# A change to a kernel

A Trainium2 kernel in raw Bass. Each change is traced through the code before it is run; then its result is given, and at the end why.

## The inputs

From the reference program:

~~~python
D_MODEL = 1024
BATCH = 1
SEQ = 1024
DEPTH = 1
D_LRU = 1024
LRU_HEADS = 16
LRU_BW = D_LRU // LRU_HEADS
RG_C = 8.0
CONV_K = 4
D_SSD = 1024
SSD_HEAD_DIM = 64
SSD_HEADS = D_SSD // SSD_HEAD_DIM
SSD_GROUPS = 4
SSD_STATE = 128
SSD_CHUNK = 128
SSD_CONV_DIM = D_SSD + 2 * SSD_GROUPS * SSD_STATE
D_MIX = D_LRU + D_SSD
IN_COLS = 2 * D_LRU + D_SSD + SSD_CONV_DIM + SSD_HEADS
MOE_GROUPS = 4
EXPERTS_PER_GROUP = 8
N_EXPERTS = MOE_GROUPS * EXPERTS_PER_GROUP
TOP_K = 2
D_EXPERT = 512
MOE_BLOCK = 128
EPS = 1e-6
kernel_name = "hybrid_rglru_ssd_hmoe_trunk"
~~~

The reference program's inputs, by name, type and shape:

~~~text
x: float32 [1, 1024, 1024]
norm_mix: float32 [1, 1024]
w_in: float32 [1, 1024, 5136]
lru_conv_w: float32 [1, 4, 1024]
lru_conv_b: float32 [1, 1024]
lru_wa: float32 [1, 16, 64, 64]
lru_ba: float32 [1, 16, 64]
lru_wx: float32 [1, 16, 64, 64]
lru_bx: float32 [1, 16, 64]
lru_lambda: float32 [1, 1024]
lru_norm: float32 [1, 1024]
ssd_conv_w: float32 [1, 4, 2048]
ssd_conv_b: float32 [1, 2048]
ssd_dt_bias: float32 [1, 16]
ssd_a_log: float32 [1, 16]
ssd_d: float32 [1, 16]
ssd_norm: float32 [1, 1024]
w_out: float32 [1, 2048, 1024]
norm_ffn: float32 [1, 1024]
w_coarse: float32 [1, 1024, 4]
b_coarse: float32 [1, 4]
w_fine: float32 [1, 4, 1024, 8]
b_fine: float32 [1, 4, 8]
w_gate: float32 [1, 32, 1024, 512]
w_up: float32 [1, 32, 1024, 512]
w_down: float32 [1, 32, 512, 1024]
final_norm: float32 [1024]
~~~

## The kernel

This version passes the check below. Parts that the changes do not touch are left out, as marked.

~~~python
from contextlib import ExitStack
import numpy as np
import concourse.bass as bass
from concourse import mybir
F32 = mybir.dt.float32
F32R = mybir.dt.float32r
I32 = mybir.dt.int32
ALU = mybir.AluOpType
ACT = mybir.ActivationFunctionType
AX_X = mybir.AxisListType.X
P = 128
D = 1024
SEQ = 1024
KT = D // P
TT = SEQ // P
NH = 16
HD = 64
NG = 4
CONV_K = 4
MG, EG = 4, 8
NE = MG * EG
DE = 512
# ... lines 23 to 32 left out
N_GR = 2 * len(TILES)
# ... lines 34 to 36 left out
NR = MG + NE
MAX_OVER = 15
NBLK = NE + MAX_OVER
NS_BLK = NE - 1
CH = KT + DE // P
KD = DE // P
HL = 6
GU_AT, DN_AT = KT - CH, KT
FINAL_AT = NS_BLK * CH + GU_AT
# ... lines 46 to 48 left out
for _n, _s in PV_SIZES.items():
    PV[_n] = sum(PV_SIZES[m] for m in list(PV_SIZES)[:list(PV_SIZES).index(_n)])
NPV = sum(PV_SIZES.values())
class Steps:
    def __init__(self, eng, sem):
        self.eng, self.sem, self.done, self.turn = eng, sem, 0, None
    def link(self, ins):
        ins.then_inc(self.sem, 1)
        self.done += 1
        self.eng.wait_ge(self.sem, self.done if self.turn is None else self.turn + self.done)
    def begin(self, i, per):
        self.turn, self.first, self.per = i * per, self.done, per
    def end(self, trips):
        assert self.done - self.first == self.per, (self.done - self.first, self.per)
        self.turn, self.done = None, self.first + trips * self.per
def link(eng, ins, sem, value):
    ins.then_inc(sem, 1)
    eng.wait_ge(sem, value)
# ... lines 67 to 69 left out
def overflow_blocks(eng, n_over, body):
    def some(lo, hi):
        with eng.Fori(lo, hi) as o:
            with eng.If(n_over > o):
                body(o)
    some(0, 3)
    with eng.If(n_over > 3):
        some(3, MAX_OVER)
def build(nc, a):
    with ExitStack() as ctx:
        def sb(name, shape, dt=F32):
            return ctx.enter_context(nc.sbuf_tensor(name, shape, dt))
        def sem(name):
            return ctx.enter_context(nc.semaphore(name))
        def dram(name, shape):
            return nc.dram_tensor(name, shape, F32).ap()
# ... lines 86 to 91 stand in the diff
        pv = sb("pv", [P, NPV])
        ident = sb("ident", [P, P])
        ones = sb("ones", [P, P])
        prep = sb("prep", [P, 4, 8])
        eps = sb("eps", [P, 2])
        stat = sb("stat", [P, 8, 16])
        cst = sb("cst", [P, 128 + 16 + 8 + 128])
        tri = sb("tri", [P, P])
        tab_i = sb("tab_i", [P, 2, NBLK], I32)
# ... lines 101 to 107 stand in the diff
            return stack.enter_context(nc.sbuf_tensor(name, shape, dt))
        XBX = hold(mixer, "XBX", [P, KT, SEQ])
        XBB = hold(mixer, "XBB", [P, KT, SEQ])
        XH = hold(mixer, "XH", [P, KT, SEQ], F32R)
        XL = hold(mixer, "XL", [P, KT, SEQ], F32R)
        T = hold(mixer, "T", [P, 8 * D])
        raw = hold(mixer, "raw", [P, RAW, GR])
# ... lines 115 to 130 left out
        xall = T[:, :].rearrange("p (t n) -> p t n", n=D)
        STATE, XW, XDT = (area(1024 * k, D) for k in range(3))
        BT, SM = area(3072, NG, P), area(3584, NG, P)
        LQ = [area(4096 + 1024 * q, KT, P) for q in range(2)]
        EAB, ACCL = area(6144, KT, P), area(7168, D)
        HRT = [area(1024 * s, D) for s in (0, 1, 3, 2, 4, 5, 6, 7)]
        area = area_of(M)
        TR, AA, TI, A2 = (area(1024 * k, D) for k in range(4))
        HRR = [area(4096 + 1024 * k, D) for k in range(2)]
# ... lines 140 to 142 left out
        H2, H2T = [area(0, D), area(1024, D)], area(2048, KT, P)
# ... lines 144 to 165 left out
        X2 = sb("X2", [P, TT, D])
        ring_dn = sb("ring_dn", [P, KD, D])
        split_b = sb("split_b", [P, 4, D], F32R)
        XB, YB, SGH = sb("XB", [P, D]), sb("YB", [P, D]), sb("SGH", [P, 2 * DE])
# ... lines 170 to 173 left out
        late = sb("late", [P, 8, D])
        XBS = [XB[:, :], late[:, 7, :]]
        ring_gu = sb("ring_gu", [P, KT, D])
# ... lines 177 to 184 left out
        nrow = stay[:, 2624:2624 + 2 * D + NR]
# ... lines 186 to 190 left out
        par_done, ones_ready, dg_ready, nm_mm = sems(
# ... lines 192 to 194 left out
        vr_ready, vt_mm, acs_mm, row_mm, sp_arg, sp_exp, dt_ready, scr_out = sems(
# ... lines 196 to 199 left out
        z_act, z_out, tap_u, u_ready, wblk_in, gt_mm, gate_act = sems(
# ... lines 201 to 216 left out
        pass_mm, last_mm, evac, x2_done, ss_mm, devo = sems(
            "pass_mm", "last_mm", "evac", "x2_done", "ss_mm", "devo")
# ... lines 219 to 223 left out
            def tile(*dims):
                n = int(np.prod(dims))
                t = region[:, at[0]:at[0] + n]
                at[0] += n
                assert at[0] <= region.shape[1]
                if len(dims) == 2:
                    return t.rearrange("p (a b) -> p a b", b=dims[1])
                if len(dims) == 3:
                    return t.rearrange("p (a b c) -> p a b c", b=dims[1], c=dims[2])
                return t
# ... lines 234 to 238 left out
        r_pos4, r_oh, r_pm = tile(MG), tile(MG), tile(4)
        r_fo, r_f, r_f2, r_pos8, r_o = tile(MG, EG), tile(EG), tile(EG), tile(EG), tile(EG)
        r_sum, r_pre = [tile(NE), tile(NE)], [tile(NE), tile(NE)]
        r_hit = tile(2, NE)
        tile = tiles_of(ring_gu[:, KT - 1, :])
        r_A = [tile(2, P), tile(2, P)]
        r_B = [tile(2, 2, NE), tile(2, 2, NE)]
        tile = tiles_of(late[:, 0:7, :].rearrange("p a n -> p (a n)"))
        r_exp, r_gw, r_w1 = tile(TT * (MG + 1)), tile(TT), tile(TT)
        r_tmp = tile(TT, 2, NE)
        r_cnt, r_nov, r_oinc, r_ost = tile(NE), tile(NE), tile(NE), tile(NE)
# ... lines 250 to 255 stand in the diff
            "rt_arg", "rt_exp", "rk_in", "rk_mm", "cnt_mm", "ab_in", "tab_used", "tab_ready")
        rank_bank = lambda t: 2 if t < TT - 1 else 0
        ov_in, ov_mm, ov_ready, xb_zero = sems("ov_in", "ov_mm", "ov_ready", "xb_zero")
        wch_in = [sem(f"wch_in{j}") for j in range(CH)]
        xb_in = [sem("xb_in0"), sem("xb_in1")]
        hi_made, lo_made, ch_used, xb_mm, xt_hi, xt_lo, sg_act, hid_ready = map(
            sem, ("hi_made", "lo_made", "ch_used", "xb_mm", "xt_hi", "xt_lo", "sg_act",
# ... lines 263 to 272 stand in the diff
        def param(name, i):
            return pv[:, PV[name] + i:PV[name] + i + 1]
        def xb(j):
            return XBX[:, j, :] if j < KT else XBB[:, j - KT, :]
        def chunk_of(c):
            return slice(c * P, (c + 1) * P)
        s3 = lambda t, n=P: t.rearrange("p (a n) -> p a n", n=n)
# ... lines 280 to 283 left out
        def _(sp):
            def x_tile(t):
                sp.dma_start(xall[:, t, :], a["x"][t]).then_inc(x_in[t], 16)
            def granule(at):
                if at < N_GR:
# ... lines 289 to 291 left out
                    source = a["win"][row]
                else:
                    source = a["wout"][at - N_GR]
                sp.dma_start(raw[:, at % RAW, :], source).then_inc(g_in[at % RAW], 16)
# ... lines 296 to 299 left out
            sp.dma_start(ident[:, :], a["ident"]).then_inc(const_in, 16)
# ... lines 301 to 319 left out
            for at in range(first_next):
                after(at)
                if at == 13:
                    sp.wait_ge(sp_exp, 5)
                    for rows, to in ((ACS, acs_d), (EA, ea_d)):
                        sp.dma_start(to.rearrange("c r l -> r c l"),
                                     rows.rearrange("r (c l) -> r c l", l=P)
                                     ).then_inc(scr_out, 16)
                if at == 20:
                    sp.wait_ge(scr_out, 32)
# ... lines 330 to 338 left out
            for i in range(KT):
# ... lines 340 to 349 left out
                if i < Z_LAST:
                    sp.wait_ge(z_act, i + 1)
                    sp.dma_start(z_d[i], TI).then_inc(z_out, 16)
# ... lines 353 to 358 left out
                if i >= Z_LAST:
                    sp.wait_ge(z_act, i + 1)
                    sp.dma_start(z_d[i], TI).then_inc(z_out, 16)
# ... lines 362 to 375 left out
            sp.wait_ge(z_out, 16 * 7)
# ... lines 377 to 388 left out
            for m in range(N_W):
# ... lines 390 to 394 left out
                for t in range(m - 2, m - 1) if 2 <= m < 7 else range(5, TT) if m == 7 else ():
                    sp.wait_ge(sqs, t + 1)
                    sp.wait_ge(ysl_done, t + 1)
                    sp.dma_start(X2[:, t, :], a["x"][t]).then_inc(x_in[t], 16)
                if m == 18:
                    sp.wait_ge(ss_mm, 2)
                    sp.wait_ge(yll_done, 8)
                    sp.dma_start(wr, a["wr"]).then_inc(late_in, 16)
                    sp.dma_start(nrow, a["nrow"].partition_broadcast(P)).then_inc(late_in, 16)
            sp.wait_ge(pass_mm, 16)
# ... lines 405 to 410 stand in the diff
            for j in range(KT, CH):
                sp.dma_start(ring[j], a["moe"][j]).then_inc(wch_in[j], 16)
            sp.wait_ge(tab_ready, 1)
            sp.wait_ge(xb_in[0], 16)
            sp.dma_start(ring[KT - 1], a["moe"][KT - 1]).then_inc(wch_in[KT - 1], 16)
            def load(j, e):
                sp.dma_start(ring[j], a["moe"][bass.ds(e * CH + j, 1)].rearrange(
                    "a p n -> p (a n)")).then_inc(wch_in[j], 16)
            for j in range(KT):
                sp.wait_ge(lo_made, j + 1)
                sp.dma_start(ring[j], a["moe"][CH + j]).then_inc(wch_in[j], 16)
            def block_loads(b, e, before):
                for j in range(KT):
                    sp.wait_ge(lo_made, b * CH + (GU_AT - CH + j + 1))
                    load(j, e)
                for j in range(KT, CH):
                    sp.wait_ge(lo_made, b * CH + (DN_AT - 2 * CH + j + 1))
# ... lines 428 to 433 stand in the diff
                before = sp.value_load(over_i[0:1, bass.ds(o, 1)], min_val=0, max_val=NE - 1)
                e = sp.value_load(over_i[0:1, bass.ds(o + 1, 1)], min_val=0, max_val=NE - 1)
                block_loads(o + NS_BLK, e, before)
            overflow_blocks(sp, n_over, overflow_block)
            before = sp.value_load(over_i[0:1, bass.ds(n_over, 1)], min_val=0, max_val=NE - 1)
            for j in range(KT):
                sp.wait_ge(lo_made, n_over * CH + (FINAL_AT - CH + j + 1))
                sp.dma_start(ring[j], a["moe"][(NE - 1) * CH + j]).then_inc(wch_in[j], 16)
            for j in range(KT, CH):
                sp.wait_ge(lo_made, n_over * CH + (FINAL_AT - KD + j - KT + 1))
                load(j, before)
# ... lines 445 to 459 stand in the diff
        def _(pe):
            def granule_mms(at, bank, halves, ks=range(KT // 2)):
                q, w = at % 2, at % SPL
                pe.wait_ge(g_lo, at + 1)
                for k in ks:
                    col = slice(k * P, (k + 1) * P)
                    kk = q * (KT // 2) + k
                    for n, (wp, x) in enumerate(((GH, XH), (GH, XL), (GL, XH))):
                        for h in halves:
                            mm = pe.matmul(ps[:, bank + h, :], wp[:, w, col],
# ... lines 470 to 476 left out
            def keep_warm(count, bank):
                for _ in range(count):
# ... lines 479 to 482 left out
            pe.wait_ge(dg_ready, 1)
# ... lines 484 to 486 left out
            mm.then_inc(nm_mm, 1)
            keep_warm(6, 5)
            for t in range(TT):
# ... lines 490 to 492 left out
                for k in range(KT):
                    mm = pe.transpose(ps[:, 2 * (t % 2) + k // 4, (k % 4) * P:(k % 4 + 1) * P],
                                      xn[t % 3][:, k * P:(k + 1) * P], ident[:, :])
# ... lines 496 to 671 left out
            def last_quarter(t, q):
                for k in (2 * q, 2 * q + 1):
                    if t == 0:
                        pe.wait_ge(g_lo, N_GR + W_ORDER.index(3 * KT + k) + 1)
# ... lines 676 to 680 left out
            def turn_x2(t, half):
                if half == 0:
                    wait(pe, x2t0, t)
                else:
                    pe.wait_ge(x2_done, t + 1)
                    wait(pe, x2t1, t)
                for k in range(4):
                    col = (4 * half + k) * P
                    mm = pe.transpose(ps[:, 4 + half, k * P:(k + 1) * P],
                                      X2[:, t, col:col + P], ident[:, :])
                mm.then_inc(tr1_mm if half else tr0_mm, 1)
# ... lines 692 to 702 left out
            def ranks(t):
# ... lines 704 to 706 left out
                else:
                    pe.wait_ge(x2_done, TT)
# ... lines 709 to 725 left out
            mm.then_inc(nm_mm, 1)
            for t in range(TT):
                if t >= 2:
                    pe.wait_ge(x2_done, t - 1)
# ... lines 730 to 733 left out
                if t >= 1:
                    if t == 1:
                        pe.wait_ge(wr_ready, 1)
# ... lines 737 to 756 left out
            def overflow_table():
                pe.wait_ge(ov_in, 1)
                for n in range(2 * TT):
                    mm = pe.matmul(ps[:, 7, 2 * NE:3 * NE], r_A2[:, n, :],
                                   r_B2[:, n, :, :].rearrange("p q e -> p (q e)"),
                                   start=(n == 0), stop=(n == 2 * TT - 1))
                mm.then_inc(ov_mm, 1)
            def turn_rows(buf, loads):
                pe.wait_ge(xb_in[buf], loads * 16)
# ... lines 766 to 768 left out
                mm.then_inc(xb_mm, 1)
            def split_product(bank, hi, lo, k, at, slot, last):
                pe.wait_ge(lo_made, at + 1)
                rows = slice(k * P, (k + 1) * P)
                for n, (x, w) in enumerate(((hi, WH), (hi, WL), (lo, WH))):
                    for h in range(2):
                        mm = pe.matmul(ps[:, bank + h, :], x[:, rows],
                                       w[slot % HL][:, h * 512:(h + 1) * 512],
                                       start=(k == 0 and n == 0), stop=(last and n == 2))
                mm.then_inc(ch_used, 1)
            def gate_up(b, at, slot, ks=range(KT)):
                pe.wait_ge(xt_lo, b + 1)
                wait(pe, hid_ready, b)
                for n, k in enumerate(ks):
                    split_product(0, XTH, XTL, k, at + n, slot + n, k == KT - 1)
            def down(b, at, slot):
                pe.wait_ge(ht_lo, b + 1)
                wait(pe, yb_act, b)
                for k in range(KD):
                    split_product(5, HTH, HTL, k, at + k, slot + k, k == KD - 1)
            def turn_hidden(b):
                pe.wait_ge(hid_ready, b + 1)
                for k in range(KD):
                    mm = pe.transpose(ps[:, 4, k * P:(k + 1) * P], HID[:, k * P:(k + 1) * P],
                                      ident[:, :])
# ... lines 794 to 797 left out
            gate_up(0, 0, 0)
            turn_rows(1, 1)
            turn_hidden(0)
            def turn(b, buf, loads):
                gate_up(b, b * CH + GU_AT, GU_AT)
                turn_rows(buf, loads)
                down(b - 1, b * CH + DN_AT - CH + KT, DN_AT - CH + KT)
# ... lines 805 to 810 stand in the diff
            turn(NS_BLK - 1, 1, NE // 2)
            n_over = pe.value_load(over_i[0:1, 17:18], min_val=0, max_val=MAX_OVER)
            def overflow_block(o):
                turn(o + NS_BLK, 1, o + (NE // 2 + 1))
            overflow_blocks(pe, n_over, overflow_block)
            last, at = n_over + NS_BLK, n_over * CH + FINAL_AT
            gate_up(last, at, GU_AT, range(KD))
            down(last - 1, at + KD, GU_AT + KD)
            gate_up(last, at + 2 * KD, GU_AT + 2 * KD, range(KD, KT))
            turn_hidden(last)
            down(last, at + 3 * KD, GU_AT + 3 * KD)
        @block.scalar
        def _(act):
            st = Steps(act, act_step)
            act.wait_ge(par_done, 1)
            act.activation(stat[:, 6, 0:1], eps[:, 0:1], ACT.Sqrt)
            def squares(t):
                act.wait_ge(x_in[t], 16)
                st.link(act.activation(junk, xall[:, t, :], ACT.Square,
                                       accum_out=stat[:, 0, t:t + 1]))
                act.activation(stat[:, 1, t:t + 1], stat[:, 0, t:t + 1], ACT.Sqrt,
                               bias=eps[:, 0:1], scale=1.0 / D).then_inc(dev_ready, 1)
            def upper(t):
                act.wait_ge(xt_ready, t + 1)
                act.activation(XH[:, :, t * P:(t + 1) * P], s3(pair(2 * (t % 2))), ACT.Copy
# ... lines 836 to 842 left out
            link(act, act.activation(VR, pair(4)[0:NH, :], ACT.Copy), vr_ready, 1)
            act.wait_ge(more_in, 32)
            st.link(act.activation(hrow[:, 1, :], hrow[:, 1, :], ACT.Exp))
            def conv_tile(j):
                act.wait_ge(g_used, AT["xbc", j] + 2)
                link(act, act.activation(xb(j), pair(2 * (j % 2)), ACT.Identity,
                                         bias=param("ssd_cb", j),
                                         scale=param("ssd_cw", 48 + j)), tap_x, j + 1)
# ... lines 851 to 864 left out
            act.activation(EA, pair(6)[0:NH, :], ACT.Exp).then_inc(sp_exp, 1)
# ... lines 866 to 868 left out
            act.wait_ge(scr_out, 32)
# ... lines 870 to 872 left out
            def z_tile(i, bank, scans):
                act.wait_ge(g_used, AT["z", i] + 2)
                wait(act, lru_done, scans)
                act.activation(TI, pair(bank), ACT.Silu).then_inc(z_act, 1)
            def square_lru(i):
                act.wait_ge(lru_g, i + 1)
                act.activation(AA, HRR[i % 2], ACT.Square).then_inc(sq_l, 1)
            def decay_exp(c):
                for q in range(2):
                    act.wait_ge(diff_ready, 2 * c + q + 1)
                    st.link(act.activation(LQ[q], LQ[q], ACT.Relu, scale=-1.0))
                    act.activation(LQ[q], LQ[q], ACT.Exp, scale=-1.0).then_inc(e_ready, 1)
            def lru_gates(i):
                one = slice(i, i + 1)
                wait(act, lru_g, i)
                for n, g in enumerate((0, 1) if i < Z_LAST else (1, 0)):
                    act.wait_ge(gt_mm, 2 * i + n + 1)
                    if g == 1:
                        act.wait_ge(z_out, 16 * (i + 1 if i < Z_LAST else i))
# ... lines 892 to 895 left out
                st.link(act.activation(AA, TR, ACT.Exp, bias=prep[:, 2, one],
                                       scale=prep[:, 2, one]))
                st.link(act.activation(TR, TR, ACT.Tanh, bias=prep[:, 3, one],
                                       scale=prep[:, 3, one]))
                link(act, act.activation(A2, AA, ACT.Square), a2_act, i + 1)
                act.wait_ge(m2_ready, i + 1)
                act.activation(A2, A2, ACT.Sqrt, bias=eps[:, 1:2]).then_inc(sq_act, 1)
                act.wait_ge(g_used, AT["g", i] + 2)
                act.activation(TR, pair(x_bank(i)), ACT.Gelu_apprx_tanh).then_inc(g_act, 1)
            def weigh_lru(p):
# ... lines 906 to 912 left out
                act.activation(YLH[:, p, :], HRT[p] if k < KT - 2 else HRR[k % 2], ACT.Copy,
                               scale=param("lru_norm", k)).then_inc(ylh_act, 1)
# ... lines 915 to 919 left out
            def lru_tap(i):
                act.wait_ge(g_used, AT["u", i] + 2)
                wait(act, hr_out, 16 * (i - 1))
                act.activation(HRR[i % 2], pair(y_bank(i)), ACT.Identity,
                               bias=param("lru_cb", i), scale=param("lru_cw", 24 + i)
# ... lines 925 to 947 left out
            def deviation(part, bank, count):
                act.wait_ge(ss_mm, count)
                act.activation(stat[:, 3, part], ps[:, bank, 0:TT], ACT.Sqrt, bias=eps[:, 0:1],
                               scale=1.0 / D).then_inc(devo, 1)
            deviation(slice(0, TT), 7, 1)
            weigh_lru(3)
            for k in range(KT):
# ... lines 955 to 959 left out
                act.activation(YSH[:, k, :], XBX[:, k, :], ACT.Copy,
                               scale=param("ssd_norm", k)).then_inc(ysh_act, 1)
# ... lines 962 to 964 left out
            def turned_x2(t, half):
                act.wait_ge(tr1_mm if half else tr0_mm, t + 1)
                wait(act, lg_mm, t)
                act.activation(H2T[:, 4 * half:4 * half + 4, :], s3(ps[:, 4 + half, :]),
                               ACT.Copy).then_inc(x2t1 if half else x2t0, 1)
            for t in range(TT):
# ... lines 971 to 973 left out
                act.wait_ge(x2_done, t + 1)
                st.link(act.activation(JUNK, X2[:, t, :], ACT.Square,
                                       accum_out=stat[:, 0, t:t + 1]))
                link(act, act.activation(stat[:, 1, t:t + 1], stat[:, 0, t:t + 1], ACT.Sqrt,
                                         bias=eps[:, 0:1], scale=1.0 / D), dev_ready,
# ... lines 979 to 981 left out
            def to_hi(j, b, at, slot):
                act.wait_ge(wch_in[j], b * 16 + 16)
                if not (isinstance(at, int) and at < HL):
                    act.wait_ge(ch_used, at + (1 - HL))
                act.activation(WH[slot % HL], ring[j], ACT.Copy).then_inc(hi_made, 1)
            def gates(b, used):
                act.wait_ge(ch_used, used)
# ... lines 989 to 991 left out
            def rows_hi(b):
                act.wait_ge(xb_mm, b + 1)
                act.activation(XTH[:, :], pair(2), ACT.Copy).then_inc(xt_hi, 1)
            def hidden_hi(b):
                act.wait_ge(hidt_mm, b + 1)
                act.activation(HTH[:, :], ps[:, 4, :], ACT.Copy).then_inc(ht_hi, 1)
            def rows_out(b, used):
                act.wait_ge(ch_used, used)
                wait(act, y_out, b * 16)
                act.activation(YB[:, :], pair(5), ACT.Copy).then_inc(yb_act, 1)
            act.wait_ge(last_mm, TT)
            for buf in range(2):
                act.activation(s3(XBS[buf]), ones[:, :].unsqueeze(1).to_broadcast([P, KT, P]),
                               ACT.Copy, scale=0.0).then_inc(xb_zero, 1)
# ... lines 1006 to 1009 left out
            act.wait_ge(rt_arg, 1)
            link(act, act.activation(r_exp, r_exp, ACT.Exp), rt_exp, 1)
# ... lines 1012 to 1017 left out
            for j in range(KT // 2):
                to_hi(j, 1, CH + GU_AT + j, GU_AT + j)
            hidden_hi(0)
            def turn(b):
                for j in range(KT // 2, KT):
                    to_hi(j, b, b * CH + (GU_AT + j), GU_AT + j)
                for j in range(KT, CH):
                    to_hi(j, b - 1, b * CH + (DN_AT - CH + j), DN_AT - CH + j)
                gates(b, b * CH + (GU_AT + KT))
                rows_hi(b + 1)
                for j in range(KT // 2):
                    to_hi(j, b + 1, b * CH + (CH + GU_AT + j), GU_AT + j)
                hidden_hi(b)
                rows_out(b - 1, b * CH + DN_AT)
            turn(1)
            with act.Fori(2, NS_BLK) as b:
                turn(b)
            n_over = act.value_load(over_i[0:1, 17:18], min_val=0, max_val=MAX_OVER)
            def overflow_block(o):
                turn(o + NS_BLK)
            overflow_blocks(act, n_over, overflow_block)
            last, at = n_over + NS_BLK, n_over * CH + FINAL_AT
            for j in range(KT, CH):
                to_hi(j, last - 1, at + (j - KD), GU_AT + j - KD)
            for j in range(KT // 2, KT):
                to_hi(j, last, at + (j + KD), GU_AT + j + KD)
            rows_out(last - 1, at + 2 * KD)
            for j in range(KT, CH):
# ... lines 1046 to 1069 stand in the diff
            link(dve, dve.tensor_tensor(
                s3(DG), ident[:, :].unsqueeze(1).to_broadcast([P, KT, P]),
                pv[:, PV["norm_mix"]:PV["norm_mix"] + KT].unsqueeze(2).to_broadcast([P, KT, P]),
                ALU.mult), dg_ready, 1)
            def lower(t):
                dve.wait_ge(xh_ready, t + 1)
                cols = slice(t * P, (t + 1) * P)
                dve.tensor_tensor(XL[:, :, cols], s3(pair(2 * (t % 2))),
                                  XH[:, :, cols].bitcast(F32), ALU.subtract
                                  ).then_inc(xl_ready, 1)
            for t in range(TT + 2):
                if t < TT:
                    dve.wait_ge(dev_ready, t + 1)
                    st.link(dve.reciprocal(stat[:, 2, t:t + 1], stat[:, 1, t:t + 1]))
                    if t == 0:
                        dve.wait_ge(nm_mm, 1)
                    if t >= 3:
                        dve.wait_ge(xt_ready, t - 2)
                    dve.scalar_tensor_tensor(xn[t % 3], xall[:, t, :], stat[:, 2, t:t + 1],
                                             pair(6), ALU.mult, ALU.mult).then_inc(xn_ready, 1)
                if t >= 2:
                    lower(t - 2)
            def softplus_tail(v, e, s, s2, p, out):
                st.link(dve.tensor_scalar(s, e, 2.0, None, ALU.add))
                st.link(dve.reciprocal(s, s))
# ... lines 1095 to 1097 left out
                for n in (13, 11, 9, 7, 5, 3):
                    st.link(dve.scalar_tensor_tensor(p, p, 1.0 / n, s2, ALU.add, ALU.mult))
                st.link(dve.scalar_tensor_tensor(p, p, 1.0, s, ALU.add, ALU.mult))
                st.link(dve.tensor_scalar(p, p, 2.0, None, ALU.mult))
                st.link(dve.scalar_tensor_tensor(out, v, 0.0, p, ALU.max, ALU.add))
# ... lines 1103 to 1177 left out
            def chunk(c):
# ... lines 1179 to 1191 left out
                for q in range(2):
                    dve.wait_ge(e_ready, 2 * c + q + 1)
                    half = LQ[q].rearrange("p (g k) l -> p g k l", g=NG)
# ... lines 1195 to 1320 left out
            for m in range(3 * TT):
# ... lines 1322 to 1332 left out
                dve.scalar_tensor_tensor(x2, ps[:, t, :], stat[:, 4, part + t:part + t + 1], x2,
                                         ALU.mult, ALU.add).then_inc(evac, 1)
            dve.wait_ge(late_in, 48)
            dve.wait_ge(nm_mm, 2)
# ... lines 1337 to 1372 left out
            link(dve, dve.tensor_tensor(r_exp[:, TT * MG:], r_m[1], r_m[0], ALU.subtract),
                 rt_arg, 1)
            def multiples(vals, op, out):
                st.link(dve.tensor_scalar(out, vals, float(P), None, op))
                for m in range(2, TT):
                    st.link(dve.scalar_tensor_tensor(out, vals, float(P * m), out, op, ALU.add))
# ... lines 1379 to 1381 left out
            def overflow_counts():
                multiples(r_cnt, ALU.is_gt, r_nov)
                st.link(dve.tensor_tensor_scan(r_oinc, ones[:, 0:NE], r_nov, 0.0, ALU.mult, ALU.add))
                st.link(dve.tensor_tensor(r_ost, r_oinc, r_nov, ALU.subtract))
                multiples(flat(r_rk), ALU.is_ge, r_J)
                st.link(dve.scalar_tensor_tensor(r_slot, r_J, -float(P), flat(r_rk), ALU.mult,
                                                 ALU.add))
                st.link(dve.tensor_tensor(r_tmp, r_M, r_ost.unsqueeze(1).unsqueeze(1).to_broadcast(
                    [P, TT, 2, NE]), ALU.mult))
                reduce(r_os, r_tmp.rearrange("p t k e -> p (t k) e"), ALU.add)
                st.link(dve.tensor_tensor(r_os, r_os, r_J, ALU.add))
                st.link(dve.tensor_scalar(r_g, r_J, 0.0, None, ALU.is_gt))
                r_is_last = r_M[:, :, :, NE - 1].rearrange("p t k -> p (t k)")
                st.link(dve.scalar_tensor_tensor(r_fin, r_is_last, r_oinc[:, NE - 1:NE],
                                                 r_is_last, ALU.mult, ALU.add))
                st.link(dve.tensor_tensor(r_blk, r_os, r_fin, ALU.subtract))
                st.link(dve.tensor_tensor(r_blk, r_blk, r_g, ALU.mult))
                st.link(dve.tensor_tensor(r_blk, r_blk, r_fin, ALU.add))
            def overflow_rows():
                n = 2 * TT
                bn = lambda t, w: t.unsqueeze(2).to_broadcast([P, n, w])
                dve.tensor_tensor(r_A2, iota.unsqueeze(1).to_broadcast([P, n, P]), bn(r_slot, P),
                                  ALU.is_equal)
                st.link(dve.tensor_tensor(r_B2[:, :, 1, :], iota[:, 1:17].unsqueeze(1)
                                          .to_broadcast([P, n, 16]), bn(r_blk, 16),
                                          ALU.is_equal))
                st.link(dve.tensor_tensor(r_B2[:, :, 0, :], r_B2[:, :, 1, :],
                                          bn(flat(r_rid), 16), ALU.mult))
# ... lines 1410 to 1423 stand in the diff
                dve.tensor_scalar(over[:, 1:17], over[:, 1:17], NE - 1.0, None, ALU.min)
                dve.memset(over[:, 0:1], NS_BLK - 1.0)
# ... lines 1426 to 1431 stand in the diff
            def to_lo(j, at, slot):
                dve.wait_ge(hi_made, at + 1)
                dve.tensor_tensor(WL[slot % HL], ring[j], WH[slot % HL].bitcast(F32),
                                  ALU.subtract).then_inc(lo_made, 1)
            def hidden(b):
                dve.wait_ge(sg_act, b + 1)
                dve.tensor_tensor(HID, SG, ps[:, 1, :], ALU.mult).then_inc(hid_ready, 1)
            def rows_lo(b):
                dve.wait_ge(xt_hi, b + 1)
                dve.tensor_tensor(XTL[:, :], pair(2), XTH[:, :].bitcast(F32),
# ... lines 1442 to 1457 left out
            for j in range(KT // 2):
                to_lo(j, CH + GU_AT + j, GU_AT + j)
            hidden_lo(0)
            def turn(b):
                for j in range(KT // 2, KT):
                    to_lo(j, b * CH + (GU_AT + j), GU_AT + j)
                for j in range(KT, CH):
                    to_lo(j, b * CH + (DN_AT - CH + j), DN_AT - CH + j)
                hidden(b)
                rows_lo(b + 1)
# ... lines 1468 to 1473 stand in the diff
                turn(b)
            n_over = dve.value_load(over_i[0:1, 17:18], min_val=0, max_val=MAX_OVER)
            def overflow_block(o):
                turn(o + NS_BLK)
            overflow_blocks(dve, n_over, overflow_block)
            last, at = n_over + NS_BLK, n_over * CH + FINAL_AT
            for j in range(KT, CH):
                to_lo(j, at + (j - KD), GU_AT + j - KD)
            for j in range(KT // 2, KT):
                to_lo(j, at + (j + KD), GU_AT + j + KD)
            for j in range(KT, CH):
# ... lines 1485 to 1491 stand in the diff
                                                   wts[:, k, t:t + 1], X2[:, t, :],
                                                   ALU.mult, ALU.add)
                    if k == 0:
# ... lines 1495 to 1509 stand in the diff
            one = ones[:, 0:1]
            def split(at):
                n = W_ORDER[at - N_GR] if at >= N_GR else None
                r = at % RAW
                hi, lo = (g[:, at % SPL, :] for g in (GH, GL))
                pool.wait_ge(g_in[r], 16 * (at // RAW + 1))
                if n is None:
                    wait(pool, g_used, at + 1 - SPL)
                elif n >= 3 * KT:
                    pool.wait_ge(pass_mm, 2 * TT)
                    hi, lo = (LW[:, q, n - 3 * KT, :] for q in range(2))
                else:
# ... lines 1522 to 1525 left out
                    elif (n - SPL) % KT == KT - 1:
# ... lines 1527 to 1530 left out
                st.link(pool.tensor_tensor(hi, raw[:, r, :], one.to_broadcast([P, GR]),
# ... lines 1532 to 1544 left out
            def add_squares(acc, part, first, ready, done, count):
                pool.wait_ge(ready, count)
# ... lines 1547 to 1578 left out
            def gather(b, buf, turned):
                wait(pool, xb_mm, turned)
                st.link(pool.tensor_copy(idx_g[:, buf:buf + 1], tab_i[:, 1, bass.ds(b, 1)]))
                pool.tensor_tensor(pad[:, 0:1], one, one, ALU.mult)
                pool.indirect_dma_start(
                    out=XBS[buf], out_offset=None, in_=h2_d,
                    in_offset=bass.IndirectOffsetOnAxis(ap=idx_g[:, buf:buf + 1], axis=0),
                    bounds_check=SEQ - 1, oob_is_err=False).then_inc(xb_in[buf], 16)
            def scatter(b):
                pool.wait_ge(yb_act, b + 1)
                wait(pool, y_out, b * 16)
                st.link(pool.tensor_copy(idx_s[:, :], tab_i[:, 0, bass.ds(b, 1)]))
                pool.tensor_tensor(pad[:, 1:2], one, one, ALU.mult)
                pool.indirect_dma_start(
                    out=y_d, out_offset=bass.IndirectOffsetOnAxis(ap=idx_s[:, 0:1], axis=0),
                    in_=YB[:, :], in_offset=None, bounds_check=2 * SEQ - 1,
                    oob_is_err=False).then_inc(y_out, 16)
# ... lines 1596 to 1600 left out
            scatter(0)
            pool.wait_ge(ov_ready, 1)
            with pool.Fori(1, NE // 2 - 2) as i:
                st.begin(i - 1, 4)
                gather(i * 2 + 3, 1, i * 2 + 2)
                scatter(i * 2 - 1)
                gather(i * 2 + 4, 0, i * 2 + 3)
                scatter(i * 2)
            st.end(NE // 2 - 3)
            gather(NS_BLK, 1, NS_BLK - 1)
            scatter(NS_BLK - 4)
            scatter(NS_BLK - 3)
            n_over = pool.value_load(over_i[0:1, 17:18], min_val=0, max_val=MAX_OVER)
            links = st.done
            def overflow_block(o):
                st.done = links
                st.begin(o, 2)
                gather(o + NE, 1, o + NE)
# ... lines 1619 to 1632 stand in the diff
    from concourse.bass_utils import run_bass_kernel_spmd
    f = {k: np.asarray(v) for k, v in inputs.items()}
    rows = lambda v: v.reshape(-1, P).T
    w_in = f["w_in"][0]
    w_dt = np.concatenate([w_in[:, DT_COL:], np.zeros((D, P - NH), np.float32)], axis=1)
    tiles = np.concatenate([w_in[:, :DT_COL], w_dt], axis=1).reshape(2, KT // 2, P, -1, P)
    tiles = tiles.transpose(3, 0, 2, 1, 4).reshape(-1, 2, P, GR)
# ... lines 1640 to 1645 left out
    for g, name in enumerate(("lru_wa", "lru_wx")):
        for q in range(2):
            s = slice(HD * q, HD * (q + 1))
            wblk[:, s, g, s] = f[name][0].reshape(KT, 2, HD, HD)[:, q]
    pv = np.concatenate([
        rows(f["norm_mix"][0]), rows(f["lru_conv_w"][0]), rows(f["lru_conv_b"][0]),
        rows(f["lru_ba"][0].reshape(-1)), rows(f["lru_bx"][0].reshape(-1)),
        rows(f["lru_lambda"][0]), rows(f["lru_norm"][0]), rows(f["ssd_norm"][0]),
        rows(f["ssd_conv_w"][0]), rows(f["ssd_conv_b"][0]),
        rows(np.repeat(f["ssd_d"][0], HD))], axis=1)
# ... lines 1656 to 1658 left out
    fine = f["w_fine"][0].transpose(1, 0, 2).reshape(D, NE)
    wr = np.concatenate([f["w_coarse"][0], fine], axis=1).reshape(KT, P, NR).transpose(1, 0, 2)
    nrow = np.concatenate([f["norm_ffn"][0], f["final_norm"], f["b_coarse"][0],
                           f["b_fine"][0].reshape(-1)])
    gu = np.stack([f["w_gate"][0].reshape(NE, KT, P, DE), f["w_up"][0].reshape(NE, KT, P, DE)],
                  axis=3).reshape(NE, KT, P, 2 * DE)
    moe = np.concatenate([gu, f["w_down"][0].reshape(NE, DE // P, P, D)], axis=1)
    n = np.arange(P, dtype=np.float32)
    tok = np.arange(TT)[None, :] * P + np.arange(P)[:, None]
    cst = np.concatenate([
        np.broadcast_to(n, (P, P)), tok + 1, SEQ + tok + 1,
        np.broadcast_to(EG - np.arange(EG), (P, EG)), n[:, None] < n[None, :]],
        axis=1).astype(np.float32)
# ... lines 1672 to 1685 left out
~~~

## The check

Each version is built for the chip and then run in the instruction-level simulator with its race detector on. The run must end, and the outputs must be finite and agree with the reference within bounds. A version can fail by a data race, a semaphore race, a deadlock, NaN or inf, wrong values, a read of memory that it has not written, or a refusal by the build. The simulator fills memory that was never written with NaN and refuses most reads of bytes that still belong to an earlier tile.

## Change 1, to the kernel above

~~~diff
--- before.py
+++ after.py
@@ -86,6 +86,7 @@
         acs_d, ea_d = dram("acs_d", [TT, NH, P]), dram("ea_d", [TT, NH, P])
         z_d, hr_d = dram("z_d", [KT, P, SEQ]), dram("hr_d", [KT, P, SEQ])
         h2_d, y_d = dram("h2_d", [SEQ, D]), dram("y_d", [2 * SEQ, D])
+        x2_d, wts_d = dram("x2_d", [SEQ, D]), dram("wts_d", [2 * SEQ, 1])
         ps = ctx.enter_context(nc.psum_tensor("ps", [P, 8, 512], F32))
         def pair(b):
             return ps[:, b:b + 2, :].rearrange("p b n -> p (b n)")
@@ -101,7 +102,8 @@
         over = sb("over", [P, 18])
         over_i = sb("over_i", [P, 18], I32)
         wts = sb("wts", [P, 2, TT])
-        pad = sb("pad", [P, 2])
+        pad = sb("pad", [P, 4])
+        row_w, tab_o, idx_f = sb("row_w", [P, 2]), sb("tab_o", [P, 16], I32), sb("idx_f", [P, 4], I32)
         idx_g, idx_s = sb("idx_g", [P, 2], I32), sb("idx_s", [P, 1], I32)
         mixer = ExitStack()
         def hold(stack, name, shape, dt=F32):
@@ -250,6 +252,7 @@
         r_J, r_slot, r_os, r_g, r_blk, r_fin = (tile(2 * TT) for _ in range(6))
         r_A2, r_B2 = tile(2 * TT, P), tile(2 * TT, 2, 16)
         r_ge = tile(16, NE)
+        r_wt, r_half = tile(P), tile(16)
         wr_ready, tr0_mm, tr1_mm, x2t0, x2t1 = sems(
             "wr_ready", "tr0_mm", "tr1_mm", "x2t0", "x2t1")
         rt_arg, rt_exp, rk_in, rk_mm, cnt_mm, ab_in, tab_used, tab_ready = sems(
@@ -263,10 +266,15 @@
                   "hid_ready"))
         hidt_mm, ht_hi, ht_lo, yb_act, y_out = map(
             sem, ("hidt_mm", "ht_hi", "ht_lo", "yb_act", "y_out"))
-        YL = [(late if t < 3 else ring_gu)[:, 2 * (t % 3):2 * (t % 3) + 2, :]
-              for t in range(TT - 2)]
-        YL += [ring_dn[:, 0:2, :], ring_dn[:, 2:4, :]]
-        FSQ = late[:, 6, :]
+        YL = [late[:, 2 * t:2 * t + 2, :] for t in range(3)]
+        YL += [ring_gu[:, 2 * t:2 * t + 2, :] for t in range(4)] + [YL[0]]
+        FSQ, ROW_X, ROW_Y = late[:, 6, :], XBS[0], XBS[1]
+        ORDER = [0, 1, TT, 2, 3, 4, 5, 6, 7]
+        BY_POOL = (0, 2, 4)
+        x2_out, x2_from = z_out, 16 * (TT - 1)
+        wts_out, wts_from = scr_out, 32
+        row_in, row_from = xb_in[0], 16 * (NE // 2)
+        wt_ready, wt_mm, wt_done, row_done = wr_ready, nm_mm, dg_ready, rt_arg
         x3_ready, dev3, inv3, scaled, o_early, o_ready, out_done = map(
             sem, ("x3_ready", "dev3", "inv3", "scaled", "o_early", "o_ready", "out_done"))
         block = ctx.enter_context(nc.Block())
@@ -405,6 +413,8 @@
             for j in range(KT - 1):
                 sp.dma_start(ring[j], a["moe"][j]).then_inc(wch_in[j], 16)
             for t in range(TT):
+                sp.wait_ge(x2_done, t + 1)
+                sp.dma_start(x2_d[P * t:P * (t + 1), :], X2[:, t, :]).then_inc(x2_out, 16)
                 sp.wait_ge(h2_ready, t + 1)
                 sp.dma_start(h2_d[P * t:P * (t + 1), :], H2[t % 2]).then_inc(h2_out[t % 2], 16)
             sp.wait_ge(last_mm, TT)
@@ -428,6 +438,9 @@
                     load(j, before)
             with sp.Fori(2, NS_BLK) as e:
                 block_loads(e, e, e - 1)
+            sp.wait_ge(wt_done, 2)
+            sp.dma_start(wts_d.rearrange("(r p) o -> r (p o)", p=P), r_wt[0:2 * TT, :]
+                         ).then_inc(wts_out, 16)
             sp.wait_ge(ov_ready, 1)
             n_over = sp.value_load(over_i[0:1, 17:18], min_val=0, max_val=MAX_OVER)
             def overflow_block(o):
@@ -445,15 +458,21 @@
             for j in range(KT, CH):
                 sp.wait_ge(lo_made, n_over * CH + (FINAL_AT + KD + j - KT + 1))
                 sp.dma_start(ring[j], a["moe"][(NE - 1) * CH + j]).then_inc(wch_in[j], 16)
-            sp.wait_ge(y_out, n_over * 16 + NE * 16)
+            sp.wait_ge(wts_out, wts_from + 16)
+            sp.wait_ge(row_in, row_from + 16 * 4)
+            sp.wait_ge(y_out, n_over * 16 + NS_BLK * 16)
             for t in range(TT):
+                if 3 <= t < 7:
+                    sp.wait_ge(lo_made, n_over * CH + (FINAL_AT + (KD if t < 5 else KD + KT)))
+                elif t == 7:
+                    sp.wait_ge(x3_ready, 1)
                 sp.dma_start(YL[t], y_d.rearrange("(k t p) d -> t p k d", p=P, k=2)[t]
                              ).then_inc(x_in[t], 16)
             for t in range(TT):
-                if t < TT // 2:
-                    sp.wait_ge(o_early, t + 1)
+                if t in BY_POOL:
+                    sp.wait_ge(o_early, BY_POOL.index(t) + 1)
                 else:
-                    sp.wait_ge(o_ready, t - TT // 2 + 1)
+                    sp.wait_ge(o_ready, t + 1 - sum(p < t for p in BY_POOL))
                 sp.dma_start(a["out"][t], X2[:, t, :]).then_inc(out_done, 16)
             sp.wait_ge(out_done, 16 * TT)
         @block.tensor
@@ -805,6 +824,9 @@
                 turn_hidden(b)
             turn(1, 0, 2)
             overflow_table()
+            pe.wait_ge(wt_ready, 2)
+            pe.transpose(ps[0:2 * TT, 7, 0:P], wts[:, :, :].rearrange("p k t -> p (k t)"),
+                         ident[:, :]).then_inc(wt_mm, 1)
             with pe.Fori(1, NE // 2 - 1) as i:
                 turn(i * 2, 1, i + 1)
                 turn(i * 2 + 1, 0, i + 2)
@@ -1046,24 +1068,22 @@
                 to_hi(j, last, at + (j + KD), GU_AT + j + KD)
             gates(last, at + 3 * KD)
             hidden_hi(last)
-            rows_out(last, at + 4 * KD)
-            for t in range(TT):
-                act.wait_ge(x3_ready, t + 1)
-                st.link(act.activation(FSQ, X2[:, t, :], ACT.Square,
-                                       accum_out=stat[:, 4, t:t + 1]))
-                if t % 4 == 3:
-                    half = slice(t - 3, t + 1)
-                    link(act, act.activation(stat[:, 5, half], stat[:, 4, half], ACT.Sqrt,
-                                             bias=eps[:, 0:1], scale=1.0 / D), dev3, t // 4 + 1)
-                if t == 3:
-                    act.wait_ge(inv3, 1)
-                if 3 <= t < 7:
-                    act.activation(X2[:, t - 3, :], X2[:, t - 3, :], ACT.Copy,
-                                   scale=stat[:, 6, t - 3:t - 2]).then_inc(scaled, 1)
+            for n, t in enumerate(ORDER):
+                rows = X2[:, t, :] if t < TT else ROW_X
+                act.wait_ge(x3_ready, n + 1)
+                st.link(act.activation(FSQ, rows, ACT.Square, accum_out=stat[:, 4, t:t + 1]))
+                act.activation(stat[:, 5, t:t + 1], stat[:, 4, t:t + 1], ACT.Sqrt,
+                               bias=eps[:, 0:1], scale=1.0 / D).then_inc(dev3, 1)
+                p = ORDER[n - 1]
+                if n >= 1 and p in BY_POOL:
+                    act.wait_ge(inv3, BY_POOL.index(p) + 1)
+                    act.activation(X2[:, p, :], X2[:, p, :], ACT.Copy,
+                                   scale=stat[:, 6, p:p + 1]).then_inc(scaled, 1)
         @block.vector
         def _(dve):
             st = Steps(dve, dve_step)
             st.link(dve.memset(eps[:, 0:1], EPS))
+            dve.memset(row_w[:, :], 0.0)
             dve.memset(eps[:, 1:2], 1e-30).then_inc(par_done, 1)
             link(dve, dve.memset(ones[:, :], 1.0), ones_ready, 1)
             dve.wait_ge(const_in, 32)
@@ -1410,14 +1430,15 @@
                 by_token = r_B2[:, :, 1, :].rearrange("p (t k) e -> p t k e", k=2)
                 link(dve, dve.tensor_tensor(by_token, by_token, r_rid[:, :, 0:1].unsqueeze(3)
                                             .to_broadcast([P, TT, 2, 16]), ALU.mult), ov_in, 1)
-            def overflow_table():
+            def weights():
                 dve.wait_ge(rt_exp, 1)
                 reduce(r_gw, r_exp[:, 0:TT * MG].rearrange("p (t g) -> p t g", g=MG), ALU.add)
                 st.link(dve.scalar_tensor_tensor(r_w1, r_exp[:, TT * MG:], 1.0, r_gw, ALU.add,
                                                  ALU.mult))
                 st.link(dve.reciprocal(wts[:, 0, :], r_w1))
-                st.link(dve.tensor_tensor(wts[:, 1, :], wts[:, 0, :], r_exp[:, TT * MG:],
-                                          ALU.mult))
+                link(dve, dve.tensor_tensor(wts[:, 1, :], wts[:, 0, :], r_exp[:, TT * MG:],
+                                            ALU.mult), wt_ready, 2)
+            def overflow_table():
                 st.link(dve.tensor_tensor(r_ge, iota[:, 0:16].unsqueeze(2).to_broadcast(
                     [P, 16, NE]), r_oinc.unsqueeze(1).to_broadcast([P, 16, NE]), ALU.is_ge))
                 reduce(over[:, 1:17], r_ge, ALU.add)
@@ -1426,6 +1447,13 @@
                 st.link(dve.tensor_copy(over[:, 17:18], r_oinc[:, NE - 1:NE]))
                 st.link(dve.tensor_copy(over_i[:, :], over[:, :]))
                 dve.wait_ge(ov_mm, 1)
+                dve.wait_ge(wt_mm, 3)
+                own = ps[:, 7, 2 * NE:2 * NE + 16]
+                st.link(dve.tensor_scalar(r_half, own, SEQ - 8192.0, -2.0 * SEQ, ALU.is_ge,
+                                          ALU.mult))
+                st.link(dve.scalar_tensor_tensor(tab_o[:, :], own, SEQ + 8192.0, r_half, ALU.add,
+                                                 ALU.add))
+                dve.tensor_copy(r_wt[0:2 * TT, :], ps[0:2 * TT, 7, 0:P]).then_inc(wt_done, 1)
                 link(dve, dve.tensor_scalar(
                     tab_i[:, :, NS_BLK:NBLK], ps[:, 7, 2 * NE:3 * NE].rearrange(
                         "p (q e) -> p q e", q=2), 8192.0, None, ALU.add), ov_ready, 1)
@@ -1468,6 +1496,7 @@
                 for j in range(KT // 2):
                     to_lo(j, b * CH + (CH + GU_AT + j), GU_AT + j)
                 hidden_lo(b)
+            weights()
             turn(1)
             overflow_table()
             with dve.Fori(2, NS_BLK) as b:
@@ -1485,7 +1514,8 @@
                 to_lo(j, at + (j + KD), GU_AT + j + KD)
             hidden(last)
             hidden_lo(last)
-            for t in range(TT):
+            dve.wait_ge(x2_out, x2_from + 16 * TT)
+            def token_sum(t):
                 dve.wait_ge(x_in[t], 16 * 3)
                 for k in range(2):
                     ins = dve.scalar_tensor_tensor(X2[:, t, :], YL[t][:, k, :],
@@ -1495,15 +1525,32 @@
                         st.link(ins)
                     else:
                         ins.then_inc(x3_ready, 1)
-                if t == 3 or t == TT - 1:
-                    half = slice(t - 3, t + 1)
-                    dve.wait_ge(dev3, t // 4 + 1)
-                    link(dve, dve.reciprocal(stat[:, 6, half], stat[:, 5, half]), inv3,
-                         t // 4 + 1)
-            for t in range(TT // 2, TT):
-                dve.scalar_tensor_tensor(X2[:, t, :], X2[:, t, :], stat[:, 6, t:t + 1],
-                                         nrow[:, D:2 * D], ALU.mult, ALU.mult
-                                         ).then_inc(o_ready, 1)
+            def row_sum():
+                dve.wait_ge(row_in, row_from + 16 * 5)
+                st.link(dve.scalar_tensor_tensor(ROW_X, ROW_Y, row_w[:, 1:2], ROW_X, ALU.mult,
+                                                 ALU.add))
+                dve.wait_ge(ch_used, at + 4 * KD)
+                dve.scalar_tensor_tensor(ROW_X, pair(5), row_w[:, 0:1], ROW_X, ALU.mult, ALU.add
+                                         ).then_inc(x3_ready, 1)
+            def normalized(n):
+                t = ORDER[n]
+                dve.wait_ge(dev3, n + 1)
+                inverse = dve.reciprocal(stat[:, 6, t:t + 1], stat[:, 5, t:t + 1])
+                if t in BY_POOL:
+                    inverse.then_inc(inv3, 1)
+                    return
+                st.link(inverse)
+                rows, done = (X2[:, t, :], o_ready) if t < TT else (ROW_X, row_done)
+                dve.scalar_tensor_tensor(rows, rows, stat[:, 6, t:t + 1], nrow[:, D:2 * D],
+                                         ALU.mult, ALU.mult).then_inc(done, 1)
+            for n, t in enumerate(ORDER):
+                if t < TT:
+                    token_sum(t)
+                else:
+                    row_sum()
+                if n >= 1:
+                    normalized(n - 1)
+            normalized(TT)
         @block.gpsimd
         def _(pool):
             st = Steps(pool, pool_step)
@@ -1619,14 +1666,45 @@
                 scatter(o + (NS_BLK - 2))
             overflow_blocks(pool, n_over, overflow_block)
             st.turn, st.done = n_over * 2, links
-            for b in range(NS_BLK - 2, NS_BLK + 1):
-                scatter(n_over + b)
+            scatter(n_over + (NS_BLK - 2))
+            def last_rows(col, out, source, count):
+                pool.indirect_dma_start(
+                    out=out, out_offset=None, in_=source,
+                    in_offset=bass.IndirectOffsetOnAxis(ap=idx_f[:, col:col + 1], axis=0),
+                    bounds_check=count - 1, oob_is_err=False).then_inc(row_in, 16)
+            pool.wait_ge(xb_mm, NS_BLK)
+            pool.wait_ge(x2_out, x2_from + 16 * TT)
+            pool.wait_ge(wts_out, wts_from + 16)
+            pool.tensor_copy(idx_f[:, 0:1], tab_i[:, 1, bass.ds(n_over + NS_BLK, 1)])
+            pool.tensor_copy(idx_f[:, 1:2], tab_i[:, 0, bass.ds(n_over + NS_BLK, 1)])
+            st.link(pool.tensor_copy(idx_f[:, 2:3], tab_o[:, bass.ds(n_over, 1)]))
+            pool.tensor_tensor(pad[:, 2:3], one, one, ALU.mult)
+            pool.indirect_dma_start(
+                out=y_d, out_offset=bass.IndirectOffsetOnAxis(ap=idx_f[:, 1:2], axis=0),
+                in_=X2[:, 0, :], in_offset=None, bounds_check=2 * SEQ - 1,
+                oob_is_err=False).then_inc(row_in, 16)
+            last_rows(0, ROW_X, x2_d, SEQ)
+            last_rows(1, row_w[:, 0:1], wts_d, 2 * SEQ)
+            last_rows(2, row_w[:, 1:2], wts_d, 2 * SEQ)
+            scatter(n_over + (NS_BLK - 1))
+            pool.wait_ge(xb_mm, n_over + (NS_BLK + 1))
+            pool.wait_ge(y_out, n_over * 16 + NS_BLK * 16)
+            pool.wait_ge(row_in, row_from + 16 * 4)
+            pool.tensor_tensor(pad[:, 3:4], one, one, ALU.mult)
+            last_rows(2, ROW_Y, y_d, 2 * SEQ)
             st.turn = None
-            for t in range(TT // 2):
-                pool.wait_ge(scaled, t + 1)
+            for n, t in enumerate(BY_POOL):
+                pool.wait_ge(scaled, n + 1)
                 pool.tensor_tensor(X2[:, t, :], X2[:, t, :], nrow[:, D:2 * D], ALU.mult
                                    ).then_inc(o_early, 1)
-            pool.wait_ge(y_out, n_over * 16 + NE * 16)
+            pool.wait_ge(row_done, 2)
+            pool.wait_ge(out_done, 16 * TT)
+            pool.indirect_dma_start(
+                out=a["out"].rearrange("t p d -> (t p) d"),
+                out_offset=bass.IndirectOffsetOnAxis(ap=idx_f[:, 0:1], axis=0),
+                in_=ROW_X, in_offset=None, bounds_check=SEQ - 1,
+                oob_is_err=False).then_inc(row_in, 16)
+            pool.wait_ge(row_in, row_from + 16 * 6)
             pool.wait_ge(scr_out, 32)
 def kernel(**inputs):
     import concourse.bacc as bacc
~~~

### Trace

1. The hunks in diff order.
- DRAM `x2_d` and `wts_d` are added.
- SBUF: `pad` widens to 4, and `row_w`, `tab_o`, `idx_f` are added (2 + 16 + 4 words).
- `r_wt` and `r_half` are added in `late`.
- `YL`, `ROW_X`, `ROW_Y`, `ORDER`, `BY_POOL` are set, and the semaphores `z_out`, `scr_out`, `xb_in[0]`, `wr_ready`, `nm_mm`, `dg_ready`, `rt_arg` get second names.
- SP stores X2 into `x2_d`, stores `r_wt` into `wts_d`, and has new waits before the YL loads and the output stores.
- PE adds a transpose of `wts` into PSUM bank 7.
- ACT drops the last `rows_out` and squares in `ORDER`.
- DVE zeroes `row_w`, splits out `weights()`, computes `tab_o`, copies `r_wt`, and sums the last block's rows directly from banks 5 and 6.
- Pool replaces the last scatter by a prefill, gathers and a final scatter to `out`.

2. Semaphore bases that can be counted. `nm_mm` is raised at the two printed `mm.then_inc(nm_mm, 1)` lines, so the new increment makes 3, matching `dve.wait_ge(wt_mm, 3)`. `dg_ready` goes 1 to 2, matching `sp.wait_ge(wt_done, 2)`. `rt_arg` goes 1 to 2, matching `pool.wait_ge(row_done, 2)`. For `wr_ready`, PE waits for 1 earlier and `link(..., wt_ready, 2)` makes 2.

3. `row_from` is 16 * 16 = 256. Buffer 0 gathers even blocks; the loop's last trip, i = 13, gives `gather(30, 0, 29)`, so blocks 0, 2, ..., 30 make 16 gathers. The prefill and three gathers add 64 and the ROW_Y gather makes 16 * 5. The fifth is issued only after a wait for the first four, so no threshold is met by the wrong DMA. The count agrees.

4. Is `y_out` right with one scatter fewer? Scatters now run over blocks 0 to n_over + 30, which is n_over + 31 in all; SP and Pool wait for `n_over * 16 + NS_BLK * 16`, the same number.

5. `x2_from = 16 * (TT - 1)` assumes seven increments on `z_out` before. The visible stores sit under `if i < Z_LAST` and `if i >= Z_LAST` within `range(KT)`, while the passing code waits `sp.wait_ge(z_out, 16 * 7)`. Lines that could cut the eighth short are left out, so whether the base is 112 or 128 stays undecided here.

6. Is `ROW_X` free when gathered? It is XB. `pool.wait_ge(xb_mm, NS_BLK)` means blocks 0 to 30 are turned, and block 30 was buffer 0's last user. `ROW_Y` is `late[:, 7, :]`, gathered after `xb_mm` reaches n_over + 32, which covers the final block. Both are closed by those waits.

7. YL reuse: t = 7 takes `YL[0]` after `x3_ready` 1, whose increment follows both products of token tile 0. Tiles 3 to 6 lie in `ring_gu` and wait on `lo_made`. The first, t = 3, uses slots 0 and 1 after FINAL_AT + 4 lowered chunks; slots 0 to 3 are the ones PE consumes first as range(KD). That holds.

8. The intended index arithmetic. An overflow column holds row id − 8192, or 0 for an empty slot. For row 5, `r_half` is 0 and `tab_o` = −8187 + 9216 = 1029. For row 1029, −7163 is at least −7168, so −2048 is added and the result is 5. An empty slot gives 7168, out of bounds and skipped. The formula is sound if PSUM still holds the table.

9. Does PSUM still hold it? PE's `overflow_table()` writes `ps[:, 7, 2 * NE:3 * NE]`, which is columns 64 to 95 of bank 7 on all partitions, and raises `ov_mm`. The next PE instructions are `pe.wait_ge(wt_ready, 2)` and `pe.transpose(ps[0:2 * TT, 7, 0:P], ...)`. That output is partitions 0 to 15, columns 0 to 127. Columns 64 to 95 of partitions 0 to 15 are in both.

10. Could DVE read the table before the transpose? No: it runs `dve.wait_ge(ov_mm, 1)` and then `dve.wait_ge(wt_mm, 3)`, and only afterwards reads `own = ps[:, 7, 64:80]` and, later, the `tab_i` source `ps[:, 7, 2 * NE:3 * NE]`. Both reads follow the overwrite on every schedule. The Trainium skill's PSUM page says that a matmul's start flag clears only bits, and a transpose writes its output data over what was there; nothing preserves the older sums. Every access is ordered, so this is not a race.

11. The values on partitions 0 to 15 are therefore routing weights of tokens 64 to 95 of a tile. A weight w is a probability product between 0 and 1, so `tab_i[0:16, :, 31:47]` becomes 8192 + w, converted to 8192 or 8193. The bounds are SEQ − 1 = 1023 and 2 * SEQ − 1 = 2047, with `oob_is_err=False`. Slots 0 to 15 of every overflow block and of the final block are skipped, in gather and scatter alike. `tab_o` there is about 9216 + w − 2048 = 7168, also skipped.

12. What do the readers get? Each row of `y_d` belongs to one (token, choice) pair and is written only by the scatter of its slot or, for the final block, by the prefill. Expert 31 has 2048 / 32 = 64 rows on average, and its first 128 ranks make the final block, so slots 0 to 15 are normally occupied. Their scatter is gone, and the prefill from `X2[:, 0, :]` uses the same spoiled `idx_f[:, 1:2]`, so it skips them too. About 16 rows of `y_d` are never written by any printed line.

13. SP loads all of `y_d` into `YL[t]`. `token_sum` multiplies by `wts` and adds to X2, so a NaN row reaches X2. The final scatter to `out` would replace such rows, but its index `idx_f[:, 0:1]` is 8192 there and skips. The NaN row remains in `out`. The load is a plain in-bounds DMA of a DRAM tensor, so the visible effect is NaN rather than a refusal.

14. Remaining places. The transpose has 128 contraction rows, 16 output partitions and 128 columns of fp32, which is legal. `r_wt` is read by SP before the YL loads, closed by the `wts_out` wait. `pair(5)` has one PSUM tensor operand in `row_sum`, which is allowed.

15. Weighing: the overlap in bank 7 is certain on every schedule and leaves unwritten `y_d` rows that feed the output. The `z_out` base is only possible trouble, and finite wrong values would need `y_d` to hold something. The forecast is NaN in the output.

Verdict before the run: it produces NaN or inf (chance of passing: 4 in 100).

### Result

The version produced NaN or inf.

~~~text
NonfiniteError: y_d has 5120 nan elements, 1.953125%
~~~

## Trying a fix

Steps 9 to 12 found it: the transpose overwrites table columns 64 to 95 of bank 7. The 5120 NaN elements of `y_d` are five rows of 1024, and 1.953125% makes the read 256 rows, one `YL` load. The repair needs disjoint columns for both weight accesses.

~~~diff
--- before.py
+++ after.py
@@ -826,5 +826,5 @@
             overflow_table()
             pe.wait_ge(wt_ready, 2)
-            pe.transpose(ps[0:2 * TT, 7, 0:P], wts[:, :, :].rearrange("p k t -> p (k t)"),
+            pe.transpose(ps[0:2 * TT, 7, 3 * NE:3 * NE + P], wts[:, :, :].rearrange("p k t -> p (k t)"),
                          ident[:, :]).then_inc(wt_mm, 1)
             with pe.Fori(1, NE // 2 - 1) as i:
@@ -1454,5 +1454,6 @@
                 st.link(dve.scalar_tensor_tensor(tab_o[:, :], own, SEQ + 8192.0, r_half, ALU.add,
                                                  ALU.add))
-                dve.tensor_copy(r_wt[0:2 * TT, :], ps[0:2 * TT, 7, 0:P]).then_inc(wt_done, 1)
+                dve.tensor_copy(r_wt[0:2 * TT, :], ps[0:2 * TT, 7, 3 * NE:3 * NE + P]
+                                ).then_inc(wt_done, 1)
                 link(dve, dve.tensor_scalar(
                     tab_i[:, :, NS_BLK:NBLK], ps[:, 7, 2 * NE:3 * NE].rearrange(
~~~

Columns 96 to 223 lie in the same bank, clear of the table at 64 to 95 and within 512. The transpose may clear written-bits but not the finished sums, and no later matmul accumulates onto them. The existing waits still order both reads. The remaining risks are a left-out use of those columns and the undecided `z_out` base, which the NaN stop could have hidden; a pass remains likely. Chance of passing: 82 in 100.

The patched version passed the check.

The pass confirms that moving the transpose and its reader to columns 96 to 223 of bank 7 cures the fault; the patched version was not run on a chip. No wait is added and no part of the change is given up. The two hunks belong together and neither was tested alone. The doubts about a left-out use of those columns and about the `z_out` base did not come true in this check; they rested on left-out lines.

## Why change 1 failed

The rule is that a later write to the same PSUM bytes, even an ordered one, replaces the older data or adds to it, so nothing else may be written to a result's bytes until its last read. It follows from the page's account of the accumulate flags: a matmul with `first_mm` overwrites the elements it names and elsewhere in the zero region clears bits, not data. Before the change, no printed instruction wrote bank 7 between `ov_mm` and DVE's read.

If the transpose overwrites on a chip as it did here, the same rows are skipped and stale DRAM enters the sums; not run there.

The trace in hindsight. Steps 9 to 12 decided it: columns 64 to 95 lie inside 0 to 127, and both DVE reads come after `wt_mm`.

Step 15 says "The forecast is NaN in the output"; the run stopped on `y_d`. Step 13 is right that NaN shows, but its "The NaN row remains in `out`" describes a point the run did not reach: the message names `y_d` itself, so the run stopped where those rows were read. Step 10 credits the skill page with "a transpose writes its output data over what was there"; for fp32 that depends on the flag, as the page says never accumulating only of 1- and 2-byte elements.

Step 12's "About 16 rows" counts the final block alone, though step 11 includes overflow blocks; its occupancy is an estimate. The encoding in step 8 rests on left-out lines. The `z_out` base doubted in step 5 is unchanged in the patched version, so it did not fail this check.

To carry over. When a matmul or transpose is added into a PSUM bank that already holds a result, compare its full column and partition range with every range still to be read there. Waits preserve the older data only where they put its last read before the new write.
